# A change to a kernel

A Trainium2 kernel in raw Bass. Each change is traced through the code before it is run; then its result is given, and at the end why.

## The inputs

From the reference program:

~~~python
D_MODEL = 1024
BATCH = 1
SEQ = 512
DEPTH = 2
HEAD_DIM = 64
SB_HEADS = 4
MLA_HEADS = 4
RWKV_HEADS = 8
SB_WIDTH = SB_HEADS * HEAD_DIM
MLA_WIDTH = MLA_HEADS * HEAD_DIM
RWKV_WIDTH = RWKV_HEADS * HEAD_DIM
MIX_WIDTH = SB_WIDTH + MLA_WIDTH + RWKV_WIDTH
MLA_Q_LORA = 192
MLA_KV_LORA = 128
MLA_NOPE_DIM = 64
MLA_ROPE_DIM = 32
MLA_V_DIM = HEAD_DIM
ROPE_THETA = 10000.0
RWKV_DECAY_LORA = 64
RWKV_AAA_LORA = 64
RWKV_GATE_LORA = 128
RWKV_GN_EPS = 64e-5
SB_COLS = 3 * SB_WIDTH
MLA_COLS = MLA_Q_LORA + MLA_KV_LORA + MLA_ROPE_DIM
RWKV_COLS = 3 * RWKV_WIDTH + RWKV_DECAY_LORA + RWKV_AAA_LORA + RWKV_GATE_LORA
IN_COLS = SB_COLS + MLA_COLS + RWKV_COLS
D_FF = 2816
CONV_WIDTH = 3
Q_BLOCK = 128
LN_EPS = 1e-5
RMS_EPS = 1e-6
DEEPNORM_ALPHA = (2 * DEPTH) ** 0.25
DEEPNORM_BETA = (8 * DEPTH) ** -0.25
N_MIXERS = 2
N_LAYERS_A = (DEPTH + N_MIXERS - 1) // N_MIXERS
N_LAYERS_B = DEPTH // N_MIXERS
LRU_WIDTH = D_MODEL
LRU_HEADS = 4
CONV_WIDTH_2 = 4
LRU_C = 8.0
def setup_inputs(seed=0):
    out = dict(first_inputs(seed))
    for name, value in second_inputs(seed + 1).items():
        if name != "x":
            out[name + "_2"] = value
    return out
def setup_inputs(seed=0):
    import zlib
    import numpy as np
    out = dict(_drawn_inputs(seed))
    spreads = {}
    factors = {'mla_q_norm': 8.0,
     'mla_kv_norm': 8.0,
     'rwkv_w2': 8.0,
     'rwkv_a0': 7.211,
     'rwkv_k_k': 5.611,
     'rwkv_k_a': 4.78,
     'rwkv_gn_g': 8.0,
     'rwkv_gn_b': 8.0,
     'ffn_conv_b': 8.0,
     'norm_mix_g_2': 3.414,
     'lru_b_y_2': 8.0,
     'lru_b_in_2': 5.911,
     'lru_conv_b_2': 5.516,
     'lru_b_a_2': 8.0,
     'lru_b_x_2': 8.0,
     'lru_b_out_2': 22.199,
     'norm_ffn_g_2': 3.641,
     'pool_scale_2': 4.137}
    for name, (base, spread) in spreads.items():
        noise = np.random.default_rng([zlib.crc32(name.encode()), seed]).standard_normal(out[name].shape)
        drawn = base * np.exp(spread * noise) if base else spread * noise
        out[name] = __import__('jax').numpy.asarray(drawn.astype(out[name].dtype))
    for name, factor in factors.items():
        out[name] = (out[name] * factor).astype(out[name].dtype)
    return out
~~~

## The kernel

This version passes the check below. Parts that the changes do not touch are left out, as marked.

~~~python
from contextlib import ExitStack, contextmanager
import numpy as np
import concourse.bass as bass
from concourse import mybir
F32 = mybir.dt.float32
F32R = mybir.dt.float32r
I32 = mybir.dt.int32
ALU = mybir.AluOpType
ACT = mybir.ActivationFunctionType
AX_X = mybir.AxisListType.X
P = 128
S = 512
# ... lines 13 to 15 left out
BLOCKS = S // P
DEPTH = 2
HD = 64
# ... lines 19 to 25 left out
DECAY = float(np.exp(-0.5))
LN_EPS, RMS_EPS, GN_EPS = 1e-5, 1e-6, 64e-5
NEG = -1e30
# ... lines 29 to 34 stand in the diff
for _g in GROUPS1:
# ... lines 36 to 49 left out
class Place:
    def __init__(self, pair0, use0, special):
        self.pair0, self.use0, self.special = pair0, use0, special
    def chunk(self, s, i=0):
        return self.pair0 * 2 + s + i * 2
    def landed(self, s, i=0):
        return (self.pair0 + s // 2 + i + 1) * 16
    def use(self, s, i=0):
        return self.use0[s % 2] + uses_before(s, self.special) + i
def place1(layer):
    return Place(layer * (LC // 2), [layer * USES1[0], layer * USES1[1]], SPECIAL1)
# ... lines 61 to 69 left out
    at, out = 0, {}
# ... lines 71 to 98 left out
    inv = 1.0 / (np.float32(10000.0) ** (np.arange(0, 32, 2, dtype=np.float32) / np.float32(32)))
# ... lines 100 to 110 left out
LN_EXP = "natural_log_exp_and_others"
# ... lines 112 to 114 left out
    def __init__(self, eng, sem, apart=None):
        self.eng, self.sem, self.base, self.n, self.apart = eng, sem, 0, 0, apart
# ... lines 117 to 119 left out
        wait = self.apart or type(self.eng).wait_ge
# ... lines 121 to 123 left out
        base, n = self.base, self.n
# ... lines 125 to 128 left out
        self.base, self.n = base, n + count * calls
def build(nc, x_in, stream, mod_stream, vecs1, vecs2, consts, c_rows, out):
    ctx = ExitStack()
    with ctx:
# ... lines 133 to 135 left out
        def at(name, shape, offset, dt=F32):
            size = 4 * int(np.prod(shape[1:]))
            assert offset + size <= limit, (name, offset, size, limit)
            return nc.alloc_sbuf_tensor_at(name, shape, dt, offset=offset)
        def sb(name, shape, dt=F32):
# ... lines 141 to 144 left out
        xh_at = top[0]
        xh = sb("xh", [P, KT, S], F32R)
        xl_at = top[0]
# ... lines 148 to 160 left out
        cc = sb("cc", [P, 4, 8])
# ... lines 162 to 165 left out
        hats = at("hats", [P, 5, 4, S], front_at)
        krv = hats[:, 2:5].rearrange("q n p t -> q (n p) t")
        norm_sum = at("norm_sum", [P, S], krv_at)
        norm_sq = at("norm_sq", [P, S], krv_at + 2048)
        sq = at("sq", [P, 2, S], krv_at + 4096)
# ... lines 171 to 177 stand in the diff
                self.at = start
# ... lines 179 to 182 left out
        rg = Region(front_at)
        sbq = rg("sbq", [P, 2, S])
        sbk = rg("sbk", [P, 2, S])
# ... lines 186 to 190 left out
        rg = Region(r0)
        vsb_at = rg.at
# ... lines 193 to 197 left out
        at0 = rg.at
# ... lines 199 to 202 left out
        rg = Region(at0)
# ... lines 204 to 207 left out
        wts_at = rg.at
# ... lines 209 to 211 left out
        rg = Region(wts_end)
        gg = rg("gg", [P, 4, S])
        bl = rg("bl", [P, 2, 4, S])
        aa, cum = bl[:, 0], bl[:, 1]
        lh = at("lora_in_h", [P, 2, S], sig_at, F32R)
        ll = at("lora_in_l", [P, 2, S], sig_at + 4096, F32R)
# ... lines 218 to 244 stand in the diff
        hidl = rg("hidl", [P, 8, S], F32R)
# ... lines 246 to 258 left out
        rg = Region(blk2_at)
# ... lines 260 to 262 left out
        dbank = [ctx.enter_context(nc.psum_tensor(f"dense{i}", [P, S], F32)) for i in range(2)]
        aux = [ctx.enter_context(nc.psum_tensor(f"aux{i}", [P, S], F32)) for i in range(6)]
        def sem(name):
            return ctx.enter_context(nc.semaphore(name))
        def const(name, rows=slice(0, P), n=None, off=0):
            n = n if n is not None else dict(CONSTS)[name]
            return cst[rows, VC[name] + off:VC[name] + off + n]
# ... lines 270 to 281 left out
        pe_chunk = sem("pe_chunk")
        pe_half, hi_half, lo_half = sem("pe_half"), sem("hi_half"), sem("lo_half")
        bank_free = [sem("bank0_read"), sem("bank1_read")]
# ... lines 285 to 294 left out
        shift_a = sem("shift_a")
# ... lines 296 to 301 left out
        z_ready, w_act, mx_ready, w_ready = (sem("z_ready"), sem("w_act"), sem("mx_ready"),
                                             sem("w_ready"))
        t_ready, wT_ready, av_done = sem("t_ready"), sem("wT_ready"), sem("av_done")
        mixh_ready, mixl_ready = sem("mixh_ready"), sem("mixl_ready")
# ... lines 306 to 312 stand in the diff
        zero_ready, prep_pe, prep_read = sem("zero_ready"), sem("prep_pe"), sem("prep_read")
        diag_copied, cross_masked = sem("diag_copied"), sem("cross_masked")
        lb_masked, n_masked, lk_masked = sem("lb_masked"), sem("n_masked"), sem("lk_masked")
        eye_ready, pb_zero, inv_step, inv_turned = (sem("eye_ready"), sem("pb_zero"),
                                                    sem("inv_step"), sem("inv_turned"))
        xt_ready, p_pe, p_read, q_pe, q_added = (sem("xt_ready"), sem("p_pe"), sem("p_read"),
                                                 sem("q_pe"), sem("q_added"))
# ... lines 320 to 337 left out
        UNITS = [(kind, pair, i, e) for kind in ("sb", "mla") for pair in range(2)
                 for i in range(BLOCKS) for e in range(2)]
        NU = len(UNITS)
        zbank = (aux[0], aux[1], aux[3])
        KRV_PARTS = KT * (len(C_KRV) - 1)
        SB_UNITS = NU // 2
        KRV_AT = [next(u for u in range(SB_UNITS)
                       if (u + 1) * KRV_PARTS // SB_UNITS >= KT * (c + 1))
# ... lines 346 to 354 stand in the diff
        def span(b, half):
            return slice(b * P + HD * half, b * P + HD * half + HD)
        def block_at(b):
            return slice(b * P, (b + 1) * P)
        def heads(a):
            return a.rearrange("q (p t) -> q p t", p=4)
        def pairs(a):
            return a.rearrange("q (p n t) -> q p n t", p=4, n=2)
        def mask(name):
            return const(name).unsqueeze(1).unsqueeze(1).to_broadcast([P, 4, 2, HD])
        def wait_apart(eng, sem, value):
            eng.wait_ge(sem, value)
            eng.nop(nofuse=True)
# ... lines 368 to 413 left out
        def _(pe):
# ... lines 415 to 582 left out
            def attention(L, pl):
# ... lines 584 to 599 left out
                def turn(u):
                    i = UNITS[u][2]
                    pe.wait_ge(w_ready, L * NU + u + 1)
                    if u >= 1:
                        pe.wait_ge(wT_ready, L * NU + u)
# ... lines 605 to 608 left out
                def values(u):
                    kind, pair, i, e = UNITS[u]
                    q = (2 if kind == "mla" else 0) + pair
# ... lines 612 to 617 stand in the diff
                        m = pe.matmul(o, v[:, j, 128 * pair + 64 * e:128 * pair + 64 * e + 64],
# ... lines 619 to 621 left out
                def krv_part(u):
                    for n in range(u * KRV_PARTS // SB_UNITS, (u + 1) * KRV_PARTS // SB_UNITS):
                        s, k = C_KRV[1 + n // KT], n % KT
                        if k == 0:
                            pe.wait_ge(lo_done, pl.chunk(s) + 1)
                            pe.wait_ge(bank_free[s % 2], pl.use(s))
                        m = triple(s, k, xh, xl)
                        if k == KT - 1:
                            m.then_inc(pe_chunk, 1)
# ... lines 631 to 648 stand in the diff
                pe.wait_ge(up_dve, L * 4 + 4)
# ... lines 650 to 652 left out
                for u in range(NU):
# ... lines 654 to 656 left out
                        pe.wait_ge(lora_read, L * 12 + 12)
# ... lines 658 to 708 stand in the diff
                                r = HALVES[c]
# ... lines 710 to 717 stand in the diff
                    if b >= 2:
                        pe.wait_ge(p_read, L * 4 + b - 1)
                    for p in range(4):
                        for e in range(2):
                            for c in range(2):
                                r, h = HALVES[c], 2 * p + e
                                m = pe.matmul(o[r, h * 32:h * 32 + 32], mtU[r, p, span(b, e)],
                                              x32[r, p * 8 + b * 2 + e, :],
                                              start=True, stop=True)
                    m.then_inc(p_pe, 1)
# ... lines 728 to 734 stand in the diff
                            for c in range(2):
                                r, h = HALVES[c], 2 * p + e
                                m = pe.matmul(o[r, h * 32:h * 32 + 32], pb[r, b % 2, h, :],
                                              xT32[r, p * 8 + b * 2 + e, :],
                                              start=True, stop=True)
                    m.then_inc(q_pe, 1)
                pe.wait_ge(inv_turned, L * 2 + 2)
                pe.wait_ge(cross_masked, L * 4 + 4)
                pe.wait_ge(pb_zero, L + 1)
                pe.wait_ge(prep_read, L * 36 + 36)
                for b in range(BLOCKS):
                    product(0, b)
                    if b:
                        solved(b - 1)
                solved(BLOCKS - 1)
# ... lines 750 to 848 left out
            for L in range(DEPTH):
# ... lines 850 to 858 left out
                dense(pl, C_WAG + 1, 0, xh, xl)
                latent_up(L, pl)
# ... lines 861 to 869 stand in the diff
                        solve(L, b + 1)
# ... lines 871 to 876 left out
                paired(pl, C_WO, L * 3 + 1, lambda k: pe.wait_ge(mixl_ready, L * 8 + 8),
# ... lines 878 to 942 left out
        def _(act):
# ... lines 944 to 1004 left out
            def keep_own(s, dst, col):
                act.activation(dst, dbank[s % 2][:], ACT.Copy, scale=one_minus[:, col:col + 1])\
                   .then_inc(shift_a, 1)
            def projections(L, pl):
# ... lines 1009 to 1059 left out
                act.activation(wag[:, 1, :], wag[:, 1, :], ACT.Sigmoid).then_inc(wag_ready, 1)
                act.wait_ge(wag_ready, L + 1)
                for j in range(2):
                    act.activation(lh[:, j, :], wag[:, j, :], ACT.Copy).then_inc(lh_ready, 1)
                for n, h in enumerate(UP_HEADS):
                    if n < 3:
                        act.wait_ge(up_pe, L * 5 + 3 + n)
                    else:
                        act.wait_ge(pe_chunk, pl.chunk(C_UP + 1) + 1)
                    act.activation(qh[0:64, h, :], aux[h][0:64, :], ACT.Copy).then_inc(up_act, 1)
# ... lines 1070 to 1076 stand in the diff
                        act.wait_ge(lora_pe, L * 11 + n + 1)
                    else:
                        act.wait_ge(pe_chunk, pl.chunk(C_LORA) + 1)
# ... lines 1080 to 1083 left out
                    else:
                        if p >= 2:
                            act.wait_ge(cum_ready, L * 4 + p - 1)
# ... lines 1087 to 1090 left out
            def attention(L, pl):
# ... lines 1092 to 1106 left out
                def turned(u):
                    n = (UNITS[u][2] + 1) * P
                    act.wait_ge(t_ready, L * NU + u + 1)
                    if u >= 2:
                        act.wait_ge(av_done, L * NU + u - 1)
                    act.activation(wT[:, u % 2, 0:n], aux[2][:, 0:n], ACT.Copy)\
                       .then_inc(wT_ready, 1)
                def pair_out(q):
# ... lines 1115 to 1120 stand in the diff
                        act.preload_act_table_set(LN_EXP)
                    if u + 1 < NU:
                        weights(u + 1)
# ... lines 1124 to 1167 stand in the diff
                act.activation(halves[:, :, 0:32], xT32[:], ACT.Copy,
                               scale=const("upper_half")).then_inc(xt_ready, 1)
                act.activation(halves[:, :, 32:64], xT32[:], ACT.Copy,
                               scale=const("lower_half")).then_inc(xt_ready, 1)
# ... lines 1172 to 1223 left out
            def hidden_hi(ready, value, slot_i, j):
                act.wait_ge(ready, value)
                act.activation(hidh[:, slot_i, :], hf[:, j, :], ACT.Copy).then_inc(hidh_ready, 1)
            for L in range(DEPTH):
# ... lines 1228 to 1235 stand in the diff
                    for j in range(2):
# ... lines 1237 to 1423 left out
        def _(dve):
            chain = Chain(dve, dve_chain)
            tt, stt, ts = dve.tensor_tensor, dve.scalar_tensor_tensor, dve.tensor_scalar
            MUL, ADD, SUB = ALU.mult, ALU.add, ALU.subtract
# ... lines 1428 to 1510 left out
            tt(cond[:], cond[:], sig_c[:], MUL).then_inc(cond_ready, 1)
            dve.wait_ge(cond_ready, 1)
            dve.wait_ge(lam_a, 1)
            chain(stt(small[:, 6, :], pv2[:, V2["lam"]:V2["lam"] + 8], 0.0, small[:, 1, :],
# ... lines 1515 to 1522 stand in the diff
                tt(rope_t[64:96, 0, :], swapped, const("rope", slice(96, 128)), MUL)
                c(tt(rope_t[64:96, 1, :], plain, const("rope", slice(64, 96)), MUL))
                return tt(dst, rope_t[64:96, 0, :], rope_t[64:96, 1, :], ADD)
            def projections(L, pl):
# ... lines 1527 to 1530 left out
                dve.wait_ge(bank_free[1], pl.use(C_MLA + 1) + 1)
# ... lines 1532 to 1546 left out
                for n, (r, t, src) in enumerate(((slice(0, P), 0, cq[:, 0, :]),
# ... lines 1548 to 1550 left out
                    low(cl[r, t, :], src, ch[r, t, :], cl_ready)
                for s in range(C_SB + 2, C_WAG):
# ... lines 1553 to 1559 stand in the diff
                    if n < 3:
                        dve.wait_ge(up_pe, L * 5 + 3 + n)
                    else:
                        dve.wait_ge(pe_chunk, pl.chunk(C_UP + 1) + 1)
# ... lines 1564 to 1569 left out
                for j in range(2):
                    dve.wait_ge(lh_ready, L * 2 + j + 1)
                    low(ll[:, j, :], wag[:, j, :], lh[:, j, :], ll_ready)
# ... lines 1573 to 1579 stand in the diff
                                           0.0, MUL, ADD).then_inc(cum_ready, 1)
                refill(pl, C_LORA)
            def attention(L, pl):
                def row_max(u):
# ... lines 1584 to 1587 left out
                    dve.wait_ge(z_ready, L * NU + u + 1)
# ... lines 1589 to 1593 left out
                def weights(u):
# ... lines 1595 to 1605 left out
                    else:
                        chain(dve.reciprocal(small[:, 13, b:b + 1], small[:, 3, b:b + 1]))
                        ts(wts[:, b, 0:n], keep[:, b, 0:n], small[:, 13, b:b + 1], None, MUL)\
                            .then_inc(w_ready, 1)
# ... lines 1610 to 1615 stand in the diff
                    if u + 1 < NU:
                        row_max(u + 1)
                    weights(u)
# ... lines 1619 to 1682 stand in the diff
                for b in range(BLOCKS):
                    dve.wait_ge(q_pe, k0 + b + 1)
                    dve.wait_ge(xt_ready, L * 2 + 2)
                    dst = halves[:, :, b, :, 32:64]
# ... lines 1687 to 1761 left out
            def residual(pl, s, i, m, alpha):
                dve.wait_ge(pe_chunk, pl.chunk(s, i) + 1)
                if alpha:
                    stt(x[:, m, :], x[:, m, :], ALPHA, dbank[s % 2][:], MUL, ADD)\
                        .then_inc(bank_free[s % 2], 1)
                else:
                    tt(x[:, m, :], x[:, m, :], dbank[s % 2][:], ADD)\
                        .then_inc(bank_free[s % 2], 1)
            for L in range(DEPTH):
# ... lines 1771 to 1779 stand in the diff
                    for j in range(2):
# ... lines 1781 to 1983 left out
        def _(pool):
# ... lines 1985 to 2007 left out
            for L in range(DEPTH):
# ... lines 2009 to 2013 left out
                pool.tensor_scalar(one_minus[:, 14:18], pv[:, V1["k_a"]:V1["k_a"] + 4], -1.0, 1.0,
                                   ALU.mult, ALU.add).then_inc(vecs_ready, 1)
# ... lines 2016 to 2019 left out
# ... lines 2020 to 2049 stand in the diff
                pool.memset(pb[:], 0.0).then_inc(pb_zero, 1)
# ... lines 2051 to 2063 stand in the diff
                    masked(lkT, b, "tri_incl", lk_masked)
                clear_sums(L * 2, mixl_ready, L * 8 + 8, True)
# ... lines 2066 to 2112 left out
def weight_stream(a):
    out = np.zeros((CHUNKS, P, CHUNK), np.float32)
    R0 = 768 + 352
    for l in range(DEPTH):
# ... lines 2117 to 2119 left out
        wag = [cols[R0 + 1536:R0 + 1664], cols[R0 + 1664:R0 + 1792]]
        krv = [cols[base + P * t:base + P * (t + 1)] for base in (R0, R0 + 512, R0 + 1024)
               for t in range(4)]
        sb = [cols[P * t:P * (t + 1)] for t in range(6)]
# ... lines 2124 to 2130 stand in the diff
        for h in range(4):
# ... lines 2132 to 2175 left out
    at = 0
    for name, n in vecs:
        v = np.zeros(n * P, np.float32)
        flat = np.ravel(values[name])
# ... lines 2180 to 2223 left out
~~~

## The check

Each version is built for the chip and then run in the instruction-level simulator with its race detector on. The run must end, and the outputs must be finite and agree with the reference within bounds. A version can fail by a data race, a semaphore race, a deadlock, NaN or inf, wrong values, a read of memory that it has not written, or a refusal by the build. The simulator fills memory that was never written with NaN and refuses most reads of bytes that still belong to an earlier tile.

## Change 1, to the kernel above

~~~diff
--- before.py
+++ after.py
@@ -29,6 +29,7 @@
 C_MLA, C_SB, C_WAG = 0, 3, 9
 C_UP, C_LORA = 11, 14
 C_KRV = (13,) + tuple(range(15, 26))
+KRV_ORDER = (4, 5, 6, 7, 0, 1, 2, 3, 8, 9, 10, 11)
 C_WO = 26
 C_FFN = []
 _s = C_WO + KT
@@ -171,7 +172,7 @@
         nt = at("nt", [P, 2, S], krv_at + 12288)
         wag_at = top[0]
         wag = sb("wag", [P, 2, S])
-        st = at("st", [P, 4, 4, HD], wag_at)
+        decay = at("decay", [P, 2, S], wag_at)
         r0 = top[0]
         class Region:
             def __init__(self, start):
@@ -218,27 +219,27 @@
         ch = at("latent_h", [P, 3, S], wts_end, F32R)
         cl = at("latent_l", [P, 3, S], wts_end + 8192, F32R)
         decay_at = rg.at
-        decay = rg("decay", [P, 2, S])
+        e1 = rg("e1", [P, 4, S])
         kk = hats[:, 1]
         bv = at("bv", [P, 4, S], sig_at)
-        e1 = at("e1", [P, 4, S], xh_at + 4 * 4 * S)
-        knorm = at("knorm", [P, 4, S], xl_at + 4 * 4 * S)
+        norm_tiles_of = (decay[:, 0, :], decay[:, 1, :], sbq[:, 0, :], sbk[:, 0, :])
         rg = Region(vsb_at)
         yc = at("yc", [P, 2, S], wts_at + 4096)
         ysq = at("ysq", [P, 2, S], decay_at)
-        nT = rg("nT", [P, 4, S])
-        mtU = rg("mtU", [P, 4, S])
-        lkT = rg("lkT", [P, 4, S])
-        XT = at("XT", [P, 4, S], vsb_at)
+        nT = hats[:, 0]
+        mtU = at("mtU", [P, 4, S], xh_at + 4 * 4 * S)
+        lkT = at("lkT", [P, 4, S], wag_at)
         diag = at("diag", [P, 32, 32], xl_at + 4 * 4 * S)
         outer = at("outer", [P, 32 * 32], xl_at + 4 * 4 * S)
         mrow = at("mrow", [P, 32, 32], xl_at + 4 * 4 * S + 4096)
+        xT32 = at("xT32", [P, 32, 32], xl_at + 4 * 4 * S)
+        x32 = at("x32", [P, 32, 32], xl_at + 4 * 4 * S + 4096)
+        inv = at("inv", [P, 32, 32], decay_at + 4096)
+        pb = at("pb", [P, 2, 8, HD], decay_at)
+        st = at("st", [P, 4, 4, HD], vsb_at + 4096)
         uw = at("uw", [P, 2, 8, 2, HD], vsb_at + 8192)
-        inv = at("inv", [P, 32, 32], at0)
-        xT32 = at("xT32", [P, 32, 32], wts_at)
-        x32 = at("x32", [P, 32, 32], wts_at + 4096)
+        XT = at("XT", [P, 4, S], vsb_at + 16384)
         gz = [at("gz0", [P, 2, 2, 4, HD], at0), at("gz1", [P, 2, 2, 4, HD], wts_at)]
-        pb = at("pb", [P, 2, 8, HD], decay_at)
         yy = hats[:, 1]
         rg = Region(r0)
         hidh = rg("hidh", [P, 8, S], F32R)
@@ -306,7 +307,7 @@
         wag_ready, lh_ready, ll_ready = sem("wag_ready"), sem("lora_h"), sem("lora_l")
         lora_pe, lora_read = sem("lora_pe"), sem("lora_read")
         cum_ready, exp_tile, kksq_ready = sem("cum_ready"), sem("exp_tile"), sem("kksq_ready")
-        khat_ready, bhat_ready = sem("khat_ready"), sem("bhat_ready")
+        aac_ready, bhat_ready, kn_used = sem("aac_ready"), sem("bhat_ready"), sem("kn_used")
         ss_pe, ss_max, kn_sd = sem("ss_pe"), sem("ss_max"), sem("kn_sd")
         bonus_read, rhat_ready = sem("bonus_read"), sem("rhat_ready")
         rkk_ready, bonus_pe, hats_ready = sem("rkk_ready"), sem("bonus_pe"), sem("hats_ready")
@@ -346,9 +347,11 @@
                   for c in range(len(C_KRV) - 1)]
         UP_HEADS = (2, 3, 0, 1)
         LORA_BANKS = (aux[4], aux[5], aux[2], aux[3])
-        BONUS_AT = (17, 18, 21, 22)
-        KEYS_AT = (24, 25, 27, 28)
-        EXP_AT = range(17, 21)
+        EXP_AT = 1
+        KEYS_AT = (5, 6, 7, 8)
+        ROOT_AT, SCALE_AT = 9, 10
+        BONUS_AT = (20, 21)
+        LEFT_B_AT, LEFT_K_AT, TURNS_AT, SOLVE_AT = 16, 22, 26, 20
         MODS = 24
         HALVES = (slice(0, HD), slice(HD, P))
         BANKS = aux + dbank
@@ -612,6 +615,8 @@
                     pe.wait_ge(wT_ready, L * NU + u + 1)
                     if i == 0 and e == 0 and q >= 2:
                         pe.wait_ge(mixl_ready, L * 8 + q - 1)
+                    if i == 0 and e == 0 and q == 1:
+                        pe.wait_ge(ss_max, L * 4 + 4)
                     v = vsb if kind == "sb" else vmla
                     o = aux[4 + q % 2][64 * e:64 * e + 64, i * P:(i + 1) * P]
                     for j in range(i + 1):
@@ -631,18 +636,15 @@
                 def bonus(p):
                     pe.wait_ge(rkk_ready, L * 4 + p + 1)
                     if p < 2:
-                        pe.wait_ge(bank_free[p], pl.use(C_WO + p))
+                        pe.wait_ge(prep_read, L * 36 + 8)
                     else:
                         pe.wait_ge(bonus_read, L * 4 + p - 1)
-                    pe.matmul(dbank[p % 2][:], const("heads"), decay[:, p % 2, :], start=True,
+                    pe.matmul(dbank[p % 2][:], const("heads"), norm_tiles_of[p], start=True,
                               stop=True).then_inc(bonus_pe, 1)
                 def key_norm(p):
                     pe.wait_ge(kksq_ready, L * 4 + p + 1)
-                    if p < 2:
-                        pe.wait_ge(bonus_read, L * 4 + p + 3)
-                    else:
-                        pe.wait_ge(ss_max, L * 4 + p - 1)
-                    pe.matmul(dbank[p % 2][:], const("heads"), decay[:, p % 2, :], start=True,
+                    pe.wait_ge(ss_max, L * 4 + p)
+                    pe.matmul(aux[5][:], const("heads"), norm_tiles_of[p], start=True,
                               stop=True).then_inc(ss_pe, 1)
                 pe.wait_ge(vtok_ready, L * 2 + 2)
                 pe.wait_ge(kh_rope, L + 1)
@@ -658,51 +660,60 @@
                     if u + 2 < NU:
                         scores(u + 2)
                     turn(u)
+                    if u in KEYS_AT:
+                        key_norm(KEYS_AT.index(u))
+                    if 0 <= u - LEFT_B_AT < 4:
+                        token_products(L, pl, u - LEFT_B_AT, 0)
+                    if u in BONUS_AT:
+                        for p in range(2):
+                            bonus(2 * BONUS_AT.index(u) + p)
+                    if 0 <= u - LEFT_K_AT < 4:
+                        token_products(L, pl, u - LEFT_K_AT, 1)
+                    if u >= TURNS_AT:
+                        for n in range(3):
+                            turned_or_solved(L, 3 * (u - TURNS_AT) + n)
                     if u >= 1:
                         values(u - 1)
-                    if u in BONUS_AT:
-                        bonus(BONUS_AT.index(u))
-                    if u in KEYS_AT:
-                        key_norm(KEYS_AT.index(u))
                 values(NU - 1)
-            def prepare_chunks(L):
+                for n in range(3 * (NU - TURNS_AT), 20):
+                    turned_or_solved(L, n)
+            def token_products(L, pl, b, which):
                 base = L * 36
-                pe.wait_ge(hats_ready, L + 1)
-                pe.wait_ge(bhat_ready, L + 1)
-                pe.wait_ge(khat_ready, L + 1)
-                pe.wait_ge(rhat_ready, L + 1)
-                def bank(i):
-                    if i >= 6:
-                        pe.wait_ge(prep_read, base + i - 5)
-                    return aux[i % 6]
-                i = 0
-                for left in (bl[:, 0], hats[:, 3]):
-                    for b in range(BLOCKS):
-                        banks = [bank(i), bank(i + 1)]
-                        for p in range(4):
-                            for c in range(2):
-                                for e in range(2):
-                                    r = HALVES[e]
-                                    o = banks[e][HALVES[c], p * P:(p + 1) * P]
-                                    m = pe.matmul(o.rearrange("q (n t) -> q n t", n=2),
-                                                  left[r, p, span(b, c)],
-                                                  hats[r, 1:3, p, span(b, c)],
-                                                  start=True, stop=True)
-                                    if p == 3 and c == 1:
-                                        m.then_inc(prep_pe, 1)
-                        i += 2
-                for src in (hats[:, 4], hats[:, 1], bl[:, 0], hats[:, 3]):
-                    for b in range(BLOCKS):
-                        o = bank(i)
-                        for p in range(4):
-                            m = pe.transpose(o[:, p * P:(p + 1) * P], src[:, p, block_at(b)],
-                                             const("ident"))
-                        m.then_inc(prep_pe, 1)
-                        i += 1
-                for b in range(BLOCKS):
-                    o = bank(i)
-                    pe.wait_ge(n_masked, L * 4 + b + 1)
-                    pe.wait_ge(prep_read, base + 16 + b + 1)
+                if which == 0 and b == 0:
+                    for j in range(2):
+                        pe.wait_ge(bank_free[j], pl.use(C_WO + j))
+                    pe.wait_ge(bhat_ready, L + 1)
+                    pe.wait_ge(hats_ready, L + 1)
+                    pe.wait_ge(rhat_ready, L + 1)
+                elif which == 0:
+                    pe.wait_ge(prep_read, base + 2 * b)
+                elif b == 0:
+                    pe.wait_ge(bonus_read, L * 4 + 4)
+                else:
+                    pe.wait_ge(prep_read, base + 8 + 2 * b)
+                    pe.wait_ge(n_masked, L * 8 + 2 * b)
+                left = hats[:, 3] if which else bl[:, 0]
+                for p in range(4):
+                    for c in range(2):
+                        for e in range(2):
+                            r = HALVES[e]
+                            o = dbank[e][HALVES[c], p * P:(p + 1) * P]
+                            m = pe.matmul(o.rearrange("q (n t) -> q n t", n=2),
+                                          left[r, p, span(b, c)], hats[r, 1:3, p, span(b, c)],
+                                          start=True, stop=True)
+                            if p == 3 and c == 1:
+                                m.then_inc(prep_pe, 1)
+            def turned_or_solved(L, n):
+                base, b, o = L * 36, n % 4, dbank[n % 2]
+                pe.wait_ge(prep_read, base + 16 + max(n - 1, 0))
+                if n < 2:
+                    pe.wait_ge(n_masked, L * 8 + 8)
+                if n < 16:
+                    src = (hats[:, 4], hats[:, 1], bl[:, 0], hats[:, 3])[n // 4]
+                    for p in range(4):
+                        m = pe.transpose(o[:, p * P:(p + 1) * P], src[:, p, block_at(b)],
+                                         const("ident"))
+                else:
                     for p in range(4):
                         for e in range(2):
                             for c in range(2):
@@ -710,8 +721,7 @@
                                 m = pe.matmul(o[r, p * P + e * HD:p * P + e * HD + HD],
                                               nT[r, p, span(b, e)], hats[r, 4, p, span(b, e)],
                                               start=True, stop=True)
-                    m.then_inc(prep_pe, 1)
-                    i += 1
+                m.then_inc(prep_pe, 1)
             def inverses(L):
                 def product(n, b):
                     o = dbank[b % 2]
@@ -728,7 +738,9 @@
                 def solved(b):
                     o = aux[4 + b % 2]
                     pe.wait_ge(p_read, L * 4 + b + 1)
-                    if b >= 2:
+                    if b < 2:
+                        pe.wait_ge(mixl_ready, L * 8 + 3 + b)
+                    else:
                         pe.wait_ge(q_added, L * 4 + b - 1)
                     for p in range(4):
                         for e in range(2):
@@ -861,9 +873,8 @@
                 dense(pl, C_KRV[0], 0, xh, xl)
                 lora(L, pl)
                 attention(L, pl)
+                inverses(L)
                 wait_apart(pe, zero_ready, L + 1)
-                prepare_chunks(L)
-                inverses(L)
                 solve(L, 0)
                 for b in range(BLOCKS):
                     if b + 1 < BLOCKS:
@@ -1070,7 +1081,7 @@
                     if n == 0:
                         done(pl, C_UP + 1)
                 done(pl, C_KRV[0])
-                keep_own(C_KRV[0], krv[:, 0, :], 2)
+                keep_own(C_KRV[0], krv[:, KRV_ORDER[0], :], KRV_ORDER[0] + 2)
                 for n in range(12):
                     p, src = n % 4, LORA_BANKS[n % 4][:]
                     if n < 11:
@@ -1115,6 +1126,24 @@
                     act.wait_ge(av_done, L * NU + 8 * q + 8)
                     act.activation(xh[:, q, :], aux[4 + q % 2][:], ACT.Copy)\
                        .then_inc(mixh_ready, 1)
+                def token_parts(b, which):
+                    upper, lower = mtU, lkT if which else bl[:, 1]
+                    for e in range(2):
+                        act.wait_ge(prep_pe, L * 36 + 8 * which + 2 * b + e + 1)
+                        src = pairs(dbank[e][:])
+                        if which:
+                            act.wait_ge(n_masked, L * 8 + 2 * b + e + 1)
+                        else:
+                            act.activation(upper[:, :, span(b, e)], src[:, :, 0], ACT.Copy)
+                        act.activation(lower[:, :, span(b, e)], src[:, :, 1], ACT.Copy)\
+                           .then_inc(prep_read, 1)
+                def turned_part(n):
+                    if n == 0:
+                        act.wait_ge(bonus_read, L * 4 + 4)
+                    act.wait_ge(prep_pe, L * 36 + 16 + n + 1)
+                    dst = (hats[:, 4], hats[:, 1], bl[:, 0], hats[:, 3], hats[:, 0])[n // 4]
+                    act.activation(dst[:, :, block_at(n % 4)], heads(dbank[n % 2][:]), ACT.Copy)\
+                       .then_inc(prep_read, 1)
                 weights(0)
                 for u in range(NU):
                     if u + 1 == SB_UNITS:
@@ -1124,44 +1153,45 @@
                     if u in KRV_AT:
                         c = KRV_AT.index(u) + 1
                         done(pl, C_KRV[c])
-                        keep_own(C_KRV[c], krv[:, c, :], c + 2)
+                        keep_own(C_KRV[c], krv[:, KRV_ORDER[c], :], KRV_ORDER[c] + 2)
                     turned(u)
-                    if u in EXP_AT:
-                        p = u - EXP_AT[0]
-                        if p == 0:
-                            act.wait_ge(pe_chunk, pl.chunk(C_WO))
-                            act.wait_ge(cum_ready, L * 4 + 4)
-                        act.activation(e1[:, p, :], cum[:, p, :], ACT.Exp, scale=-DECAY)
-                        act.activation(cum[:, p, :], cum[:, p, :], ACT.Exp, scale=DECAY)\
-                           .then_inc(exp_tile, 1)
+                    if u == EXP_AT:
+                        act.preload_act_table_set(LN_EXP)
+                        act.wait_ge(cum_ready, L * 4 + 4)
+                        act.activation(e1[:], cum[:], ACT.Exp, scale=-DECAY)
+                        act.activation(cum[:], cum[:], ACT.Exp, scale=DECAY).then_inc(exp_tile, 1)
+                    if u == ROOT_AT:
+                        tiles = (decay[:], sbq[:, 0, :], sbk[:, 0, :])
+                        act.preload_act_table_set(LN_EXP)
+                        act.wait_ge(ss_max, L * 4 + 4)
+                        for t in tiles:
+                            act.activation(t, t, ACT.Ln).then_inc(kn_sd, 1)
+                        for n, t in enumerate(tiles):
+                            act.wait_ge(kn_sd, L * 6 + n + 1)
+                            act.activation(t, t, ACT.Exp, scale=-0.5).then_inc(kn_sd, 1)
+                    if 0 <= u - LEFT_B_AT < 4:
+                        token_parts(u - LEFT_B_AT, 0)
+                    if u == LEFT_B_AT + 3:
+                        act.wait_ge(prep_read, L * 36 + 8)
+                        view = mtU[:].rearrange("q p (g t) -> q (p g) t", t=HD)
+                        for q in range(4):
+                            r = slice(32 * q, 32 * q + 32)
+                            a = act.activation(diag[r].rearrange("q t g -> q g t"),
+                                               view[r, :, 32 * (q % 2):32 * (q % 2) + 32], ACT.Copy)
+                        a.then_inc(diag_copied, 1)
+                    if 0 <= u - LEFT_K_AT < 4:
+                        token_parts(u - LEFT_K_AT, 1)
+                    if u >= TURNS_AT:
+                        for n in range(3):
+                            turned_part(3 * (u - TURNS_AT) + n)
                     if u == 16:
                         act.wait_ge(pe_chunk, pl.chunk(C_WO))
                         pair_out(0)
                     if u > 16 and u % 8 == 1:
                         pair_out(u // 8 - 1)
                 pair_out(3)
-            def recurrence_inputs(L, pl):
-                act.wait_ge(ss_max, L * 4 + 4)
-                act.activation(knorm[:], knorm[:], ACT.Ln).then_inc(kn_sd, 1)
-                act.wait_ge(kn_sd, L * 2 + 1)
-                act.activation(knorm[:], knorm[:], ACT.Exp, scale=-0.5).then_inc(kn_sd, 1)
-            def prepare_chunks(L):
-                base, i = L * 36, 0
-                for upper, lower, mid in ((mtU, bl[:, 1], 0), (nT, lkT, 1)):
-                    for b in range(BLOCKS):
-                        for e in range(2):
-                            act.wait_ge(prep_pe, base + i + 1)
-                            src = pairs(aux[i % 6][:])
-                            act.activation(upper[:, :, span(b, e)], src[:, :, 0], ACT.Copy)
-                            act.activation(lower[:, :, span(b, e)], src[:, :, 1], ACT.Copy)\
-                               .then_inc(prep_read, 1)
-                            i += 1
-                for dst in (hats[:, 4], hats[:, 1], bl[:, 0], hats[:, 3], hats[:, 0]):
-                    for b in range(BLOCKS):
-                        act.wait_ge(prep_pe, base + i + 1)
-                        act.activation(dst[:, :, block_at(b)], heads(aux[i % 6][:]), ACT.Copy)\
-                           .then_inc(prep_read, 1)
-                        i += 1
+                for n in range(3 * (NU - TURNS_AT), 20):
+                    turned_part(n)
             def scan_chunks(L):
                 act.wait_ge(inv_turned, L * 2 + 1)
                 halves = XT[:].rearrange("q p (n t) -> q (p n) t", t=HD)
@@ -1228,8 +1258,6 @@
                 pl = place1(L)
                 projections(L, pl)
                 attention(L, pl)
-                recurrence_inputs(L, pl)
-                prepare_chunks(L)
                 scan_chunks(L)
                 early(pl, C_WO, L * 3 + 1)
                 for i in range(KT // 2):
@@ -1515,8 +1543,8 @@
                       ALU.min, SUB))
             chain(ts(small[:, 6, :], small[:, 6, :], 8.0, None, MUL))
             chain(ts(small[:, 7, :], small[:, 6, :], -1.0, None, MUL))
-            def add_previous(L, pl, s, dst, col):
-                dve.wait_ge(shift_a, L * 14 + col + 1)
+            def add_previous(L, pl, s, n, dst, col):
+                dve.wait_ge(shift_a, L * 14 + n + 1)
                 stt(dst[:, 1:S], dbank[s % 2][:, 0:S - 1], vec("mu", col), dst[:, 1:S], MUL, ADD)\
                     .then_inc(bank_free[s % 2], 1)
             def rope(dst, swapped, plain, c):
@@ -1553,7 +1581,7 @@
                     refill(pl, s)
                 for j in range(2):
                     refill(pl, C_WAG + j)
-                    add_previous(L, pl, C_WAG + j, wag[:, j, :], j)
+                    add_previous(L, pl, C_WAG + j, j, wag[:, j, :], j)
                 refill(pl, C_UP)
                 def rope_head(n):
                     h = UP_HEADS[n]
@@ -1573,7 +1601,7 @@
                 for n in range(1, 4):
                     rope_head(n)
                 refill(pl, C_KRV[0])
-                add_previous(L, pl, C_KRV[0], krv[:, 0, :], 2)
+                add_previous(L, pl, C_KRV[0], 2, krv[:, KRV_ORDER[0], :], KRV_ORDER[0] + 2)
                 for p in range(4):
                     dve.wait_ge(lora_read, L * 12 + 8 + p + 1)
                     dve.tensor_tensor_scan(cum[:, p, :], const("chunk_mask"), decay[:, p % 2, :],
@@ -1610,6 +1638,27 @@
                 def pair_out(q):
                     dve.wait_ge(mixh_ready, L * 8 + q + 1)
                     low(xl[:, q, :], aux[4 + q % 2][:], xh[:, q, :], mixl_ready)
+                def left_hats():
+                    dve.wait_ge(exp_tile, L + 1)
+                    dve.wait_ge(bhat_ready, L + 1)
+                    kc = kk[:].rearrange("q p (c t) -> q (p c) t", t=HD)
+                    ec = e1[:].rearrange("q p (c t) -> q (p c) t", t=HD)
+                    stt(kc[:, :, 1:HD], kc[:, :, 1:HD], -1.0, ec[:, :, 0:HD - 1], MUL, MUL)
+                    ts(kc[:, :, 0:1], kc[:, :, 0:1], -1.0, None, MUL)
+                    dve.tensor_copy(cc[:].rearrange("q p c -> q (p c)").unsqueeze(2),
+                                    ec[:, :, HD - 1:HD]).then_inc(hats_ready, 1)
+                flat = "q a b -> q (a b)"
+                def columns_first():
+                    dve.wait_ge(diag_copied, L + 1)
+                    chain(dve.transpose(mrow[:].rearrange(flat), diag[:].rearrange(flat)))
+                    dve.wait_ge(eye_ready, L + 1)
+                    chain(dve.tensor_copy(inv[:, 1:32, 0:1], mrow[:, 1:32, 0:1]))
+                def substitute(k):
+                    n, w = 31 - k, k + 1
+                    prod = outer[:, 0:n * w].rearrange("q (t j) -> q t j", j=w)
+                    chain(tt(prod, mrow[:, k + 1:32, k:k + 1].to_broadcast([P, n, w]),
+                             inv[:, k:k + 1, 0:w].to_broadcast([P, n, w]), MUL))
+                    chain(tt(inv[:, k + 1:32, 0:w], inv[:, k + 1:32, 0:w], prod, ADD))
                 dve.wait_ge(pe_chunk, pl.chunk(C_LORA) + 1)
                 chain(dve.memset(later[:], 0.0))
                 for u in range(NU):
@@ -1619,64 +1668,50 @@
                     if u in KRV_AT:
                         c = KRV_AT.index(u) + 1
                         refill(pl, C_KRV[c])
-                        add_previous(L, pl, C_KRV[c], krv[:, c, :], c + 2)
-                    if u - 1 in BONUS_AT:
-                        p = BONUS_AT.index(u - 1)
-                        dve.wait_ge(bonus_pe, L * 4 + p + 1)
-                        tt(bv[:, p, :], dbank[p % 2][:], krv[:, 8 + p, :], MUL)\
-                            .then_inc(bonus_read, 1)
+                        add_previous(L, pl, C_KRV[c], c + 2, krv[:, KRV_ORDER[c], :],
+                                     KRV_ORDER[c] + 2)
                     if u - 1 in KEYS_AT:
                         p = KEYS_AT.index(u - 1)
                         dve.wait_ge(ss_pe, L * 4 + p + 1)
-                        ts(knorm[:, p, :], dbank[p % 2][:], 1e-12, None, ALU.max)\
-                            .then_inc(ss_max, 1)
+                        ts(norm_tiles_of[p], aux[5][:], 1e-12, None, ALU.max).then_inc(ss_max, 1)
+                    if u == SCALE_AT:
+                        for p in range(4):
+                            dve.wait_ge(kn_sd, L * 6 + max(4, 3 + p))
+                            tt(kk[:, p, :], kk[:, p, :], norm_tiles_of[p], MUL).then_inc(kn_used, 1)
+                    if u == SCALE_AT + 1:
+                        dve.wait_ge(aac_ready, L + 1)
+                        dve.wait_ge(kn_used, L * 4 + 4)
+                        tt(aa[:], kk[:], aa[:], MUL).then_inc(bhat_ready, 1)
+                    if u == SCALE_AT + 2:
+                        left_hats()
+                    if u - 1 in BONUS_AT:
+                        for p in (2 * BONUS_AT.index(u - 1), 2 * BONUS_AT.index(u - 1) + 1):
+                            dve.wait_ge(bonus_pe, L * 4 + p + 1)
+                            tt(bv[:, p, :], dbank[p % 2][:], krv[:, 8 + p, :], MUL)\
+                                .then_inc(bonus_read, 1)
+                    if 0 <= u - LEFT_K_AT < 4:
+                        for e in range(2):
+                            b = u - LEFT_K_AT
+                            dve.wait_ge(prep_pe, L * 36 + 8 + 2 * b + e + 1)
+                            tt(nT[:, :, span(b, e)], pairs(dbank[e][:])[:, :, 0],
+                               const("tri").unsqueeze(1).to_broadcast([P, 4, HD]), MUL)\
+                                .then_inc(n_masked, 1)
+                    if SOLVE_AT <= u < NU - 1:
+                        first, last = ((v - SOLVE_AT) * 30 // (NU - 1 - SOLVE_AT) + 1
+                                       for v in (u, u + 1))
+                        if u == SOLVE_AT:
+                            columns_first()
+                        for k in range(first, last):
+                            substitute(k)
                     if u == 16:
                         pair_out(0)
                     if u > 16 and u % 8 == 1:
                         pair_out(u // 8 - 1)
-                pair_out(3)
-            def recurrence_inputs(L, pl):
-                k = krv[:, 4:8, :]
-                dve.wait_ge(exp_tile, L * 4 + 4)
-                tt(k, k, cum[:], MUL).then_inc(khat_ready, 1)
-                chain(tt(aa[:], aa[:], cum[:], MUL))
-                dve.wait_ge(kn_sd, L * 2 + 2)
-                chain(tt(kk[:], kk[:], knorm[:], MUL))
-                tt(aa[:], kk[:], aa[:], MUL).then_inc(bhat_ready, 1)
-                dve.wait_ge(bhat_ready, L + 1)
-                kc = kk[:].rearrange("q p (c t) -> q (p c) t", t=HD)
-                ec = e1[:].rearrange("q p (c t) -> q (p c) t", t=HD)
-                stt(kc[:, :, 1:HD], kc[:, :, 1:HD], -1.0, ec[:, :, 0:HD - 1], MUL, MUL)
-                ts(kc[:, :, 0:1], kc[:, :, 0:1], -1.0, None, MUL)
-                dve.tensor_copy(cc[:].rearrange("q p c -> q (p c)").unsqueeze(2),
-                                ec[:, :, HD - 1:HD]).then_inc(hats_ready, 1)
-                dve.wait_ge(hats_ready, L + 1)
-                dve.memset(st[:, 0], 0.0).then_inc(zero_ready, 1)
-            def diagonals(L):
-                view = mtU[:].rearrange("q p (b n t) -> q p b n t", b=BLOCKS, n=2)
-                for b in range(BLOCKS):
-                    dve.wait_ge(prep_read, L * 36 + 2 * b + 2)
-                    for q in range(4):
-                        r = slice(32 * q, 32 * q + 32)
-                        dst = diag[r].rearrange("q t (p b n) -> q p b n t", p=4, b=BLOCKS)
-                        t = dve.tensor_copy(dst[:, :, b],
-                                            view[r, :, b, :, 32 * (q % 2):32 * (q % 2) + 32])
-                    t.then_inc(diag_copied, 1)
-            def inverses(L):
-                flat = "q a b -> q (a b)"
-                dve.wait_ge(diag_copied, L * 4 + 4)
-                chain(dve.transpose(mrow[:].rearrange(flat), diag[:].rearrange(flat)))
-                dve.wait_ge(eye_ready, L + 1)
-                chain(dve.tensor_copy(inv[:, 1:32, 0:1], mrow[:, 1:32, 0:1]))
-                for k in range(1, 31):
-                    n, w = 31 - k, k + 1
-                    prod = outer[:, 0:n * w].rearrange("q (t j) -> q t j", j=w)
-                    chain(tt(prod, mrow[:, k + 1:32, k:k + 1].to_broadcast([P, n, w]),
-                             inv[:, k:k + 1, 0:w].to_broadcast([P, n, w]), MUL))
-                    chain(tt(inv[:, k + 1:32, 0:w], inv[:, k + 1:32, 0:w], prod, ADD))
                 dve.transpose(xT32[:].rearrange("q n t -> q t n"), inv[:]).then_inc(inv_turned, 1)
                 dve.transpose(x32[:].rearrange("q n t -> q t n"),
                               inv[:].rearrange("q t j -> q j t")).then_inc(inv_turned, 1)
+                pair_out(3)
+                dve.memset(st[:, 0], 0.0).then_inc(zero_ready, 1)
             def scan_chunks(L):
                 k0 = L * 4
                 halves = XT[:].rearrange("q p (b n t) -> q p b n t", b=BLOCKS, n=2)
@@ -1771,9 +1806,6 @@
                 pl = place1(L)
                 projections(L, pl)
                 attention(L, pl)
-                recurrence_inputs(L, pl)
-                diagonals(L)
-                inverses(L)
                 scan_chunks(L)
                 early(L * 3 + 1)
                 for i in range(4):
@@ -2020,30 +2052,34 @@
                 pool.wait_ge(cl_ready, L * 3 + 3)
                 pool.wait_ge(cum_ready, L * 4 + 4)
                 wait_apart(pool, kh_rope, L + 1)
+                def landed(tile):
+                    s = C_KRV[KRV_ORDER.index(tile)]
+                    wait_apart(pool, bank_free[s % 2], place1(L).use(s) + 1)
                 for p in range(4):
-                    b, s = decay[:, p % 2, :], C_KRV[4 + p]
-                    wait_apart(pool, bank_free[s % 2], place1(L).use(s) + 1)
+                    b = decay[:, p % 2, :]
+                    landed(4 + p)
                     pool.tensor_scalar(kk[:, p, :], krv[:, 4 + p, :], vec("k_k", p), None, ALU.mult)
                     chain(pool.tensor_scalar(b, aa[:, p, :], vec("k_a", p),
                                              one_minus[:, 14 + p:15 + p], ALU.mult, ALU.add))
                     chain(pool.tensor_tensor(krv[:, 4 + p, :], krv[:, 4 + p, :], b, ALU.mult))
+                wait_apart(pool, z_ready, L * NU + 8)
                 for p in range(4):
-                    b = decay[:, p % 2, :]
-                    if p >= 2:
-                        wait_apart(pool, bonus_pe, L * 4 + p - 1)
+                    pool.tensor_tensor(norm_tiles_of[p], kk[:, p, :], kk[:, p, :], ALU.mult)\
+                        .then_inc(kksq_ready, 1)
+                wait_apart(pool, exp_tile, L + 1)
+                pool.tensor_tensor(aa[:], aa[:], cum[:], ALU.mult).then_inc(aac_ready, 1)
+                for p in range(4):
+                    b = norm_tiles_of[p]
+                    landed(p)
+                    wait_apart(pool, kn_used, L * 4 + p + 1)
                     chain(pool.tensor_scalar(b, krv[:, p, :], vec("r_k", p), None, ALU.mult))
                     pool.tensor_tensor(b, b, krv[:, 4 + p, :], ALU.mult).then_inc(rkk_ready, 1)
-                for p in range(4):
-                    if p < 2:
-                        wait_apart(pool, bonus_pe, L * 4 + p + 3)
-                    else:
-                        wait_apart(pool, ss_pe, L * 4 + p - 1)
-                    pool.tensor_tensor(decay[:, p % 2, :], kk[:, p, :], kk[:, p, :], ALU.mult)\
-                        .then_inc(kksq_ready, 1)
-                pool.wait_ge(exp_tile, L * 4 + 4)
+                wait_apart(pool, rkk_ready, L * 4 + 4)
+                pool.tensor_tensor(krv[:, 4:8, :], krv[:, 4:8, :], cum[:], ALU.mult)
                 pool.tensor_tensor(krv[:, 0:4, :], krv[:, 0:4, :], e1[:], ALU.mult)\
                     .then_inc(rhat_ready, 1)
-                wait_apart(pool, mixl_ready, L * 8 + 4)
+                pool.wait_ge(rhat_ready, L + 1)
+                wait_apart(pool, hats_ready, L + 1)
                 chain(pool.memset(inv[:], 0.0))
                 pool.memset(inv[:].rearrange("q a b -> q (a b)")[:, 0:1024:33], 1.0)\
                     .then_inc(eye_ready, 1)
@@ -2051,13 +2087,9 @@
                 def masked(t, b, name, ready):
                     v = t[:, :, block_at(b)].rearrange("q p (n t) -> q p n t", n=2)
                     pool.tensor_tensor(v, v, mask(name), ALU.mult).then_inc(ready, 1)
+                wait_apart(pool, diag_copied, L + 1)
                 for b in range(BLOCKS):
-                    pool.wait_ge(prep_read, L * 36 + 2 * b + 2)
-                    pool.wait_ge(diag_copied, L * 4 + b + 1)
                     masked(mtU, b, "cross", cross_masked)
-                for b in range(BLOCKS):
-                    pool.wait_ge(prep_read, L * 36 + 8 + 2 * b + 2)
-                    masked(nT, b, "tri", n_masked)
                 wait_apart(pool, inv_turned, L * 2 + 1)
                 for b in range(BLOCKS):
                     masked(bl[:, 1], b, "tri_incl", lb_masked)
@@ -2124,7 +2156,7 @@
         rope = cols[768 + 320:768 + 352]
         swapped = np.concatenate([rope[16:], rope[:16]])
         mla = [cols[768:896], np.concatenate([cols[896:960], rope, swapped]), cols[960:1088]]
-        for s, c in zip([*range(C_UP), *C_KRV], mla + sb + wag + krv):
+        for s, c in zip([*range(C_UP), *C_KRV], mla + sb + wag + [krv[t] for t in KRV_ORDER]):
             o[s] = chunk_of(w, c)
         uq, ukv = a["mla_w_uq"][l], a["mla_w_ukv"][l]
         q_cols = []
~~~

### Trace

1. Hunks in order.
- `KRV_ORDER` permutes the twelve KRV tiles over the chunks, in device code and in `weight_stream`.
- Layout: `decay` moves to `wag_at` and `e1` to `decay_at` (8192 bytes). `nT` becomes `hats[:, 0]`. `mtU` goes to upper `xh`; `diag`/`xT32` and `mrow`/`x32` go to upper `xl`. `lkT` is at `wag_at`, `inv` at `decay_at + 4096`, `pb` at `decay_at`, `st` and `XT` under `vsb_at`. `knorm` is replaced by `norm_tiles_of`.
- Semaphores: `khat_ready` is removed; `aac_ready` and `kn_used` are new.
- PE: `key_norm` goes to `aux[5]` at u=5..8; `token_products` u=16..19 and 22..25; `bonus` u=20,21; turns from u=26; `inverses` before the `zero_ready` wait.
- ACT: exps at u=1, roots at u=9, token parts, `diag` copy, turned parts.
- DVE: scaling at u=10..12, `nT` masking at u=22..25, substitution at u=20..30.
- Pool: norm squares, r·k products, hats, masks reordered.

2. KRV order. The first tile is `krv[:, 4, :]` with column 6, and the stream packs `krv[t] for t in KRV_ORDER`. `add_previous(..., c + 2, krv[:, KRV_ORDER[c], :], KRV_ORDER[c] + 2)` waits on `shift_a` by position and takes mu by tile. Counts are 2+12=14 per layer, matching `L * 14`. `landed(tile)` uses the inverse index. Weight, destination and coefficients agree.

3. Does the early wait on the norms deadlock? Pool needs tiles 4..7, chunks 0..3. With 88 parts over 16 units, `KRV_AT` gives u=1,2,4 for chunks 1..3. Pool also waits `z_ready, L * NU + 8`, unit 7's scores. PE issues `scores(7)` at u=5 before `key_norm(0)`, also at u=5. The last, `key_norm(3)` at u=8, waits `ss_max` 3, which DVE gives at u=8 after `weights(8)`; `turn(8)` precedes `key_norm(3)`. No cycle appears.

4. Is `aux[5]` shared safely? `values(8)`, its first attention write, runs at u=9 behind `pe.wait_ge(ss_max, L * 4 + 4)`. DVE reaches that value at u=9 after `ss_pe` 4, posted at PE u=8. Each `key_norm(p)` waits the previous read. The `lora_read` 12 wait precedes in the loop; its exact condition is left out.

5. Norm tiles. `sbq[:, 0, :]` and `sbk[:, 0, :]` serve pair 0, units 0..7, so `z_ready` 8 frees them (the body of `scores` is left out; this rests on the pair index). `decay` is free at `cum_ready` 4. The `kn_sd` count is 3 Ln + 3 Exp = 6. DVE waits `max(4, 3+p)`: 4,4,5,6, which match decay, decay, `sbq`, `sbk`. Pool overwrites tile p only after `kn_used` p+1. Right for each p.

6. Is the hat arithmetic kept? Pool does `aa*cum` into `aac_ready`; DVE at u=11 multiplies by the scaled `kk`; u=12 makes the shifted product with `-1`. r·r_k·k is formed before k is multiplied by `cum`, held by `rkk_ready` 4. The k product carries no increment, but the r product behind it posts `rhat_ready`. The Trainium skill's GPSIMD page says each core takes its share in order and completion joins all eight, so both are complete then.

7. `e1` against `inv` and `pb`. Pool memsets after its own `rhat_ready` and `wait_apart(pool, hats_ready, L + 1)`; the last DVE read of `e1` posts that. `inv` and `pb` split the 8192 bytes at 4096. Whether the enlarged `e1` fits rests on an unseen limit.

8. First token products, u=16. PE waits both banks, then `bhat_ready`, `hats_ready` and `rhat_ready`. ACT writes `mtU` in upper `xh` after `prep_pe`, which follows every KRV matmul on PE. For b=1 PE waits `prep_read` base+2; for b=3 base+6. The bonus waits base+8, and `bonus(2)` waits the first `bonus_read`, which DVE supplies at u=21 after `weights(21)`. The `which == 1` start waits `bonus_read` 4.

9. Bank collisions in the second set: DVE reads `dbank[e]` first, and ACT waits `n_masked, L * 8 + 2 * b + e + 1` before it reads the same bank. PE for b waits both counters. ACT on bank 0 beside DVE on bank 1 is disjoint. The chained conditional `mtU, lkT if which else bl[:, 1]` parses as intended.

10. `lkT` covers `wag` (4096) plus the first 4096 bytes at `vsb_at`, by the indexing the `vsb` values. Decay readers end at `bonus_read` 4; `vsb` readers end with `values(15)` at u=16, long before `prep_pe` of u=22. Pool's mask of `lkT` waits only `inv_turned`. Does that cover ACT's u=25 writes? DVE reaches the transposes after `weights(31)`, whose ACT part follows them in ACT's strict FIFO; the wait itself is in left-out lines.

11. Turned parts. n=0 waits `prep_read` 16 and `n_masked` 8; n=2 waits 17; n=19 waits 34. The bank last read by n-2 is thus free. ACT waits `bonus_read` 4 before overwriting v. For n=16..19 PE reads `nT` block b, and ACT then overwrites that same block of `hats[:, 0]`. Other blocks are untouched, so the alias is harmless. Six units times 3 is 18, and the tail does 18 and 19.

12. Substitution: u=20 gives k=1,2; u=25 gives `5*30//11+1=14` to 16; u=30 gives 28..30. All k from 1 to 30 occur once. `diag` index `(p g)` equals the old `(p b n)`. `outer` overwrites `diag` only after the chained transpose; `x32` overwrites `mrow` after the last chained update.

13. The tail. `inverses` starts in `dbank` after `prep_read` 36; `solved(0)` waits `mixl_ready` 3 for `aux[4]`, `solved(1)` waits 4 for `aux[5]`. DVE does the transposes, then `pair_out(3)`, then `st`, so V is no longer read when `st` is zeroed. `XT` is written by ACT after its own `pair_out(3)`. `cross_masked` follows `diag_copied`, which follows `prep_read` 8.

14. Does the earlier `kk[0]` or `krv[:, 4]` hit projection temporaries at `front_at`? Pool waits `cl_ready`, `cum_ready` and `kh_rope`, placing it after the latent and LoRA work. ACT's `krv[:, 4]` write has only the old pacing, and the tile's neighbours in the region are in left-out lines. This stays the open point.

15. Weighing: no printed line shows a fault. The riskiest new access is the norm squares written over `sbq`/`sbk`, closed by `wait_apart(pool, z_ready, L * NU + 8)`. The remainder is unseen layout and a possible race there. The forecast is a pass.

Verdict before the run: it passes the check (chance of passing: 77 in 100).

### Result

The version passed the check. It also gave the right result on a Trainium2 chip.

## Why change 1 passed

A near version failed with a data race:

~~~text
PsumBankConflict: PSUM bank conflict (core 0): PE WRITE(aux5) and the earlier DVE READ(aux5) both use PSUM bank 7, partitions 0-31, and nothing orders them: the earlier instruction is DVE instruction #274 and engine PE is only synchronized with DVE instructions through #273.
Prior Instruction I-12422 : DVE TensorTensor wait:S[mixh_ready]>=4 out=[dt.float32r@xl_51_set+1536:[[4096, 128], [1, 512]]] in=[dt.float32@aux5_set:[[512, 128], [1, 512]], dt.float32@xh_50_set+1536:[[4096, 128], [1, 512]]] op=AluOpType.subtract  update:S[mixl_ready]++1
[cut]
~~~

From that version to this one:

~~~diff
--- before.py
+++ after.py
@@ -739,5 +739,7 @@
                     o = aux[4 + b % 2]
                     pe.wait_ge(p_read, L * 4 + b + 1)
-                    if b >= 2:
+                    if b < 2:
+                        pe.wait_ge(mixl_ready, L * 8 + 3 + b)
+                    else:
                         pe.wait_ge(q_added, L * 4 + b - 1)
                     for p in range(4):
~~~

The place that the near version broke is `aux[5]` after `inverses(L)` moved ahead of the `zero_ready` wait. `pair_out(2)` reads `aux[4]` and `pair_out(3)` reads `aux[5]`, and `solved(0)` and `solved(1)` then write those banks.

On DVE, both transposes that raise `inv_turned` now come before `pair_out(3)`. The PE wait `inv_turned, L * 2 + 2` therefore says nothing of that read. `pe.wait_ge(mixl_ready, L * 8 + 3 + b)` asks for 3 at b=0 and 4 at b=1 in layer 0, the counts that `pair_out(2)` and `pair_out(3)` reach.

The near version lacks this wait for b < 2. Its message names the pair: a PE write of `aux5` against DVE instruction #274, a subtract with `wait:S[mixh_ready]>=4` that raises `mixl_ready`. PE is synchronized only through #273, likely the second transpose. In the old order PE waited for `zero_ready`, raised after DVE's `pair_out(3)`, before any of this.

The deciding rule is in the message and in the skill's PSUM page: PE and DVE accesses to one bank and quadrant must be ordered. This version passed the simulator and gave the right result on a chip. The near version on a chip: not run.

The trace in hindsight. The forecast was right. Step 13 decided it: it ties `solved(0)` to `mixl_ready` 3 and `solved(1)` to 4, and notes that DVE "does the transposes, then `pair_out(3)`". Step 15 ranked the `sbq`/`sbk` norm squares as riskiest, a different place from the one the near version shows.

Steps 4, 5, 7, 10 and 14 leaned on left-out lines: the `lora_read` condition, the body of `scores`, the space limit, `weights`, and the neighbours of `krv[:, 4, :]`. The pass settles the fit of the enlarged `e1`. In the simulator it also settles the doubts about `sbq`/`sbk` and the early `krv[:, 4, :]` write, since the race detector reported nothing.

To carry over. When a PE block that writes PSUM banks moves ahead of a wait, find the last reader of each bank on the other engines. Check that a remaining wait covers that very read, for example by counting it or a later compute instruction on the same engine, and not only an instruction issued before it.
